# A change to a kernel

A Trainium2 kernel in Tile for eight cores. Each change is traced through the code before it is run; then its result is given, and at the end why.

## The inputs

From the reference program:

~~~python
D_MODEL = 1024
BATCH = 1
SEQ = 1024
DEPTH = 1
SB_HEADS = 8
SB_HEAD_DIM = 128
SB_WIDTH = SB_HEADS * SB_HEAD_DIM
SB_BLOCK = 128
GDN_HEADS = 8
GDN_HEAD_DIM = 128
GDN_WIDTH = GDN_HEADS * GDN_HEAD_DIM
GDN_CONV = 4
GDN_CHUNK = 64
PEER_HEADS = 8
PEER_N_KEYS = 128
PEER_N_EXPERTS = PEER_N_KEYS * PEER_N_KEYS
PEER_D_KEY = 256
PEER_HALF = PEER_D_KEY // 2
PEER_TOPK = 16
PEER_TOKEN_BLOCK = 128
IN_WIDTH = 3 * SB_WIDTH + 3 * GDN_WIDTH + GDN_WIDTH + 2 * GDN_HEADS + 2 * D_MODEL
EPS = 1e-6
kernel_name = "hybrid_stickbreak_gdn_peer_block"
_drawn_inputs = setup_float32
def setup_float32(seed: int = 0) -> dict:
    key = jax.random.key(0)
    ks = jax.random.split(key, 20)
    f32 = jnp.float32
    nrm = lambda k, shape, scale: jax.random.normal(k, shape, f32) * scale
    gain = lambda k, shape: 1.0 + 0.02 * jax.random.normal(k, shape, f32)
    dt = jnp.exp(jax.random.uniform(ks[7], (DEPTH, GDN_HEADS), f32, np.log(1e-3), np.log(1e-1)))
    return {
        "x": jax.random.normal(ks[0], (BATCH, SEQ, D_MODEL), f32),
        "mix_norm_w": gain(ks[1], (DEPTH, D_MODEL)),
        "w_in": nrm(ks[2], (DEPTH, D_MODEL, IN_WIDTH), D_MODEL ** -0.5),
        "sb_q_norm_w": gain(ks[3], (DEPTH, SB_HEAD_DIM)),
        "sb_k_norm_w": gain(ks[4], (DEPTH, SB_HEAD_DIM)),
        "gdn_conv_w": nrm(ks[5], (DEPTH, GDN_CONV, 3 * GDN_WIDTH), GDN_CONV ** -0.5),
        "gdn_a_log": jnp.log(jax.random.uniform(ks[6], (DEPTH, GDN_HEADS), f32, 1.0, 16.0)),
        "gdn_dt_bias": dt + jnp.log(-jnp.expm1(-dt)),
        "gdn_out_norm_w": gain(ks[8], (DEPTH, GDN_HEAD_DIM)),
        "w_branch_sb": nrm(ks[9], (DEPTH, SB_WIDTH, D_MODEL), SB_WIDTH ** -0.5),
        "w_branch_gdn": nrm(ks[10], (DEPTH, GDN_WIDTH, D_MODEL), GDN_WIDTH ** -0.5),
        "w_out": nrm(ks[11], (DEPTH, D_MODEL, D_MODEL), D_MODEL ** -0.5),
        "ffn_norm_w": gain(ks[12], (DEPTH, D_MODEL)),
        "peer_w_q": nrm(ks[13], (DEPTH, D_MODEL, PEER_HEADS * PEER_D_KEY), D_MODEL ** -0.5),
        "peer_keys1": nrm(ks[14], (DEPTH, PEER_HEADS, PEER_N_KEYS, PEER_HALF), PEER_HALF ** -0.5),
        "peer_keys2": nrm(ks[15], (DEPTH, PEER_HEADS, PEER_N_KEYS, PEER_HALF), PEER_HALF ** -0.5),
        "peer_u": nrm(ks[16], (DEPTH, PEER_N_EXPERTS, D_MODEL), D_MODEL ** -0.5),
        "peer_v": nrm(ks[17], (DEPTH, PEER_N_EXPERTS, D_MODEL), PEER_TOPK ** -0.5),
    }
def setup_float32(seed=0):
    import zlib
    import numpy as np
    out = dict(_drawn_inputs(seed))
    spreads = {}
    factors = {'mix_norm_w': 2.896,
     'sb_q_norm_w': 7.777,
     'sb_k_norm_w': 7.49,
     'gdn_out_norm_w': 4.96,
     'ffn_norm_w': 24.874}
    for name, (base, spread) in spreads.items():
        noise = np.random.default_rng([zlib.crc32(name.encode()), seed]).standard_normal(out[name].shape)
        drawn = base * np.exp(spread * noise) if base else spread * noise
        out[name] = __import__('jax').numpy.asarray(drawn.astype(out[name].dtype))
    for name, factor in factors.items():
        out[name] = (out[name] * factor).astype(out[name].dtype)
    return out
def setup_inputs():
    return {k: jnp.asarray(v).astype(jnp.bfloat16) for k, v in setup_float32(0).items()}
~~~

## The kernel

This version passes the check below. Parts that the changes do not touch are left out, as marked.

~~~python
import numpy as np
import ml_dtypes
import concourse.bass as bass
import concourse.tile as tile
from concourse import mybir
from contextlib import ExitStack
F32 = mybir.dt.float32
F32R = mybir.dt.float32r
BF = mybir.dt.bfloat16
I32 = mybir.dt.int32
U32 = mybir.dt.uint32
A = mybir.ActivationFunctionType
# ... lines 13 to 15 left out
S = 1024
D = 1024
P = 128
C = 128
NCH = 8
# ... lines 21 to 23 left out
NCAND = 50
# ... lines 25 to 43 left out
class Region:
    def __init__(self, mem, lo, hi):
        self.mem, self.at, self.hi, self.rings = mem, lo * 1024, hi * 1024, {}
# ... lines 47 to 49 left out
        self.at = (o + n + 31) // 32 * 32
        assert self.at <= self.hi, (self.at, self.hi)
        return o
    def tile(self, shape, dt, name, tag=None, ring=1):
        key = tag or name
        if key not in self.rings:
            self.rings[key] = [[self.take(shape, dt) for _ in range(ring)], 0]
# ... lines 57 to 59 left out
        return self.mem.tile(shape, dt, name=name, tag=f"{name}_{o}", offset=o)
def kernel(tc, ins, outs, dbg=None):
    nc = tc.nc
    out = outs[0]
    pid = nc.partition_id()
    def dump(name, ap):
        if dbg is not None and name in dbg:
            nc.gpsimd.dma_start(out=dbg[name][tuple(slice(None) for _ in ap.shape)], in_=ap)
    with ExitStack() as top:
        mem = top.enter_context(tc.sbuf_pool(name="mem", bufs=1))
        ps = top.enter_context(tc.psum_pool(name="ps", bufs=8))
        R = lambda lo, hi: Region(mem, lo, hi)
        def bank(dt=F32, n=512):
            return ps.tile([P, n], dt, name="bk", tag="bk")
# ... lines 74 to 78 left out
        H = lambda hf: slice(hf * 512, hf * 512 + 512)
        ck = lambda ap: ap.rearrange("p (c t) -> p c t", t=C)
# ... lines 81 to 85 left out
        WSC = R(126, 152)
# ... lines 87 to 96 left out
        def load_w(off):
            raw = WSC.tile([P, 8, P], BF, "wraw", ring=3)
            nc.sync.dma_start(out=raw[:], in_=ins["w_in"][0, :, bass.ds(pid * P + off, P)].rearrange("(k p) c -> p k c", p=P))
# ... lines 100 to 114 left out
        for i, nm in enumerate(("gdn_a_log", "gdn_dt_bias")):
            nc.gpsimd.dma_start(out=ad_r[:, i:i + 1], in_=ins[nm][0:1, 0:1].to_broadcast([P, 1]), allow_slow_non_contiguous=True)
        for j in range(3):
            nc.gpsimd.dma_start(out=smr[8 + 4 * j:12 + 4 * j, :], in_=ins["gdn_conv_w"][0, :, bass.ds(pid * P + j * 1024, P)])
# ... lines 119 to 123 left out
        onesr = P0.tile([P, P], F32R, "onesr")
        nonesr = P0.tile([P, P], F32R, "nonesr")
        idf, idb = cf[:, 0, :], cb[:, 0, :]
# ... lines 127 to 129 left out
        one = P0.tile([P, 1], F32, "one")
# ... lines 131 to 133 left out
        xoT = P0.tile([P, 8, P], BF, "xoT")
# ... lines 135 to 137 left out
        qn = PR.tile([P, S], F32R, "qn")
        kn = PR.tile([P, S], F32R, "kn")
        vn = PR.tile([P, 8, P], BF, "vn")
        gqk = PR.tile([P, NCH, 2, C], F32R, "gqk")
        gv = PR.tile([P, S], F32R, "gv")
        zr = PR.tile([P, S], F32, "zr")
        gc = PR.tile([P, S], F32, "gc")
        beta = PR.tile([P, S], F32, "beta")
        nc.scalar.preload_act_table_set(LNEXP)
        XT = R(94, 126)
        xT = XT.tile([P, 8, S], F32R, "xT")
        LG = R(62, 94)
        MS = R(198, 206)
        ssq = P0.tile([P, 8], F32, "ssq")
        rs = P0.tile([P, 8], F32, "rs")
        rsb = MS.tile([P, S], F32, "rsb")
        nc.gpsimd.tensor_copy(cf[:, 0, :], idb)
        sm, sm2 = P0.tile([P, 8], F32, "sm"), P0.tile([P, 24], F32, "sm2")
        mw, cw = sm[:], sm2[:, 0:12].rearrange("p (j i) -> p j i", j=3)
        fw, qw, kw_, gow = sm2[:, 12:20], sm2[:, 20:21], sm2[:, 21:22], sm2[:, 22:23]
        ad = P0.tile([P, 2], F32, "ad")
        ab = P0.tile([P, 8, 2], BF, "ab")
        def load_x(t, on_act):
            b = bank(BF, 1024)
            for k in range(8):
                nc.tensor.transpose(b[:, k * P:(k + 1) * P], xr[t][:, k * P:(k + 1) * P], idb)
            (nc.scalar.copy if on_act else nc.vector.tensor_copy)(xT[:, :, t * P:(t + 1) * P], b[:].rearrange("p (k c) -> p k c", k=8))
        def sq_x(t):
            jk = WSC.tile([P, D], BF, "jk")
            nc.scalar.activation(out=jk[:], in_=xr[t][:], func=A.Square, accum_out=ssq[:, t:t + 1])
        def rs_of(hf):
            s4 = slice(hf * 4, hf * 4 + 4)
            nc.scalar.activation(out=rs[:, s4], in_=ssq[:, s4], func=A.Ln, scale=1.0 / D, bias=eps[:])
            nc.scalar.activation(out=rs[:, s4], in_=rs[:, s4], func=A.Exp, scale=-0.5)
        def rsb_of(hf):
            b = bank()
            for i in range(4):
                nc.tensor.matmul(b[:, i * P:(i + 1) * P], lhsT=rs[:, hf * 4 + i:hf * 4 + i + 1].to_broadcast([P, P]), rhs=idf, start=True, stop=True)
            nc.scalar.copy(rsb[:, H(hf)], b[:])
        def project(w, hf):
            b = bank()
            for k in range(8):
                nc.tensor.matmul(b[:], lhsT=w[:, k, :], rhs=xT[:, k, H(hf)], start=(k == 0), stop=(k == 7))
            return b
        def project_part(b, w, hf, ks):
            for k in ks:
                nc.tensor.matmul(b[:], lhsT=w[:, k, :], rhs=xT[:, k, H(hf)], start=(k == 0), stop=(k == 7))
        def conv_diag(j):
            dg = GP.tile([P, 4, P], F32R, "dg", ring=2)
            nc.gpsimd.tensor_tensor(out=dg[:], in0=idf.unsqueeze(1).to_broadcast([P, 4, P]), in1=cw[:, j, :].unsqueeze(2).to_broadcast([P, 4, P]), op=ALU.mult)
            return dg
        def scaled_w(off, pieces=1):
# ... lines 190 to 192 left out
            for i in range(pieces):
                kk = slice(i * n, i * n + n)
                nc.gpsimd.tensor_tensor(out=w[:, kk], in0=raw[:, kk], in1=mw[:, kk].unsqueeze(2).to_broadcast([P, n, P]), op=ALU.mult)
# ... lines 196 to 200 left out
        HT = R(24, 28)
# ... lines 202 to 204 left out
        hTf = WSC.tile([P, 8, P], F32, "hTf")
        hTh = HT.tile([P, 8, P], BF, "hTh")
        ev = lambda dst, hf, b: nc.vector.tensor_tensor(out=dst, in0=b[:], in1=rsb[:, H(hf)], op=ALU.mult)
# ... lines 208 to 211 left out
        def ev_pad(gp, hf, b):
            ev(gp[:, 4 + hf * 512:4 + hf * 512 + 512], hf, b)
# ... lines 214 to 224 left out
        gk0 = project(wk, 0)
        vpid = nc.vector.snap(pid)
        nc.vector.tensor_copy(ab[:, :, 0:1], ab16[:, :, bass.ds(vpid + 8, 1)])
        nc.vector.tensor_copy(ab[:, :, 1:2], ab16[:, :, bass.ds(vpid, 1)])
        wab = WSC.tile([P, 8, P], F32R, "wsc", ring=3)
        for i in range(2):
            nc.gpsimd.tensor_tensor(out=wab[:, :, i * 64:(i + 1) * 64], in0=ab[:, :, i:i + 1].to_broadcast([P, 8, 64]), in1=mw.unsqueeze(2).to_broadcast([P, 8, 64]), op=ALU.mult)
# ... lines 232 to 239 left out
        gab0 = project(wab, 0)
# ... lines 241 to 249 left out
        ev(ga[:, H(0)], 0, gab0)
        gk1 = project(wk, 1)
        rsb_of(1)
        gab1 = project(wab, 1)
        ev_pad(gp_k, 1, gk1)
        ev(ga[:, H(1)], 1, gab1)
# ... lines 256 to 258 left out
        nc.scalar.activation(out=ge[:], in_=ga[:], func=A.Abs)
        nc.scalar.activation(out=ge[:], in_=ge[:], func=A.Exp, scale=-1.0)
        nc.scalar.activation(out=ge[:], in_=ge[:], func=A.Ln, bias=one[:])
        nc.scalar.activation(out=nega[:], in_=ad[:, 0:1], func=A.Exp)
        def conv(j, gp, dg, sl):
            for hf in range(2):
# ... lines 265 to 267 left out
                nc.scalar.activation(out=sl[:, H(hf)], in_=b[:], func=A.Silu)
        sl1, sl0 = LG.tile([P, S], F32, "sl1"), LG.tile([P, S], F32, "sl0")
        gsil = {1: sl1, 0: sl0}
        gp_q = padded()
        for hf in range(2):
            ev_pad(gp_q, hf, project(wq_, hf))
        wv_ = scaled_w(order[2])
        dg_q = conv_diag(0)
        lo, hi = slice(0, 64), slice(64, 128)
        nc.vector.scalar_tensor_tensor(out=ge[hi, :], in0=ga[hi, :], scalar=0.0, in1=ge[hi, :], op0=ALU.min, op1=ALU.subtract)
        nc.scalar.activation(out=G[hi, :], in_=ge[hi, :], func=A.Exp)
        nc.vector.scalar_tensor_tensor(out=ge[lo, :], in0=ga[lo, :], scalar=0.0, in1=ge[lo, :], op0=ALU.max, op1=ALU.add)
        nc.vector.tensor_scalar(out=nega[:], in0=nega[:], scalar1=-1.0, scalar2=None, op0=ALU.mult)
        nc.vector.tensor_scalar(out=G[lo, :], in0=ge[lo, :], scalar1=nega[lo, 0:1], scalar2=None, op0=ALU.mult)
        conv(1, gp_k, dg_k, sl1)
        rst = MS.tile([P, S], BF, "rst")
        nc.gpsimd.memset(rst[:], 1.0)
        nc.gpsimd.memset(ck(rst[:])[:, :, 0:1], 0.0)
        nc.vector.tensor_copy(cf[:, 1:4], cb[:, 1:4, :])
        nc.vector.tensor_copy(selr[:], cf[:, 1:3, :])
        nc.vector.tensor_copy(onesr[:], onesb)
        nc.vector.tensor_copy(nonesr[:], nones)
        gp_v = padded()
        for hf in range(2):
            ev_pad(gp_v, hf, project(wv_, hf))
        w_sbq = scaled_w(order[3])
        dg_v = conv_diag(2)
        conv(0, gp_q, dg_q, sl0)
        qraw, kraw = [LG.tile([P, S], F32, "qraw", ring=2) for _ in range(2)]
        vT = MS.tile([P, S], BF, "vT")
        def sb_ev(raw, w):
            for hf in range(2):
                ev(raw[:, H(hf)], hf, project(w, hf))
        for hf in range(2):
            b = bank()
            nc.tensor.matmul(b[:], lhsT=selr[:, 0, :], rhs=G[:, H(hf)], start=True, stop=True)
            nc.vector.tensor_tensor_scan(out=gc[:, H(hf)], data0=rst[:, H(hf)], data1=b[:], initial=0.0, op0=ALU.mult, op1=ALU.add)
            b = bank()
            nc.tensor.matmul(b[:], lhsT=selr[:, 1, :], rhs=G[:, H(hf)], start=True, stop=True)
            nc.vector.tensor_copy(beta[:, H(hf)], b[:])
        PB = R(152, 198)
        cols = PB.tile([P, 4, 8], F32, "cols")
        gb = PB.tile([16, C], F32, "gb")
        nc.sync.dma_start(out=gb[0:8, :], in_=gc[0:1, :])
        nc.sync.dma_start(out=gb[8:16, :], in_=beta[0:1, :])
        sb_ev(qraw, w_sbq)
        conv(2, gp_v, dg_v, gv)
        nc.scalar.preload_act_table_set(LNEXP)
        def norm_sq(src, on_pool=False):
            sq = LG.tile([P, S], F32R, "sq", ring=2)
            if on_pool:
                nc.gpsimd.tensor_tensor(out=sq[:], in0=src, in1=src, op=ALU.mult)
            else:
                nc.scalar.activation(out=sq[:], in_=src, func=A.Square)
            return sq
        def norm(sq, src, dst, wcol, scale_in, view=lambda a: a):
            bs = [bank(), bank()]
            for hf in range(2):
                nc.tensor.matmul(bs[hf][:], lhsT=onesr[:], rhs=sq[:, H(hf)], start=True, stop=True)
            norm_tail(bs, src, dst, wcol, scale_in, view)
        def norm_r(bs, scale_in):
            r = norm_ln(bs, scale_in)
            nc.scalar.activation(out=r[:], in_=r[:], func=A.Exp, scale=-0.5)
            return r
        def norm_ln(bs, scale_in):
            r = LG.tile([P, S], F32, "rr", ring=2)
            for hf in range(2):
                nc.scalar.activation(out=r[:, H(hf)], in_=bs[hf][:], func=A.Ln, scale=scale_in, bias=eps[:])
            return r
        def norm_tail(bs, src, dst, wcol, scale_in, view=lambda a: a):
            r = norm_r(bs, scale_in)
            nc.vector.scalar_tensor_tensor(out=dst, in0=view(src), scalar=wcol, in1=view(r[:]), op0=ALU.mult, op1=ALU.mult)
        DT = PB.tile([P, 8, C], F32, "DT")
        egr = PB.tile([P, 8, C], F32, "egr")
        qe = PB.tile([P, 8, C], F32R, "qe")
        sq_k = norm_sq(sl1[:])
        sq_q = norm_sq(sl0[:], True)
        w_sbk = scaled_w(order[4])
        b = bank()
        nc.tensor.transpose(b[:, 0:16], gb[:], idf[0:16, 0:16])
        nc.vector.tensor_copy(cols[:, 0:2, :], b[:, 0:16].rearrange("p (a c) -> p a c", a=2))
# ... lines 349 to 356 stand in the diff
        DTb = PB.tile([P, 8, C], F32, "DTb")
        nc.vector.tensor_tensor(out=DTb[:], in0=DT[:], in1=ck(beta[:]), op=ALU.mult)
# ... lines 359 to 400 stand in the diff
                nat.append(bank())
            for i in range(2):
                c = c2 * 2 + i
                nc.tensor.matmul(nat[0][:, i * 256:i * 256 + P], lhsT=gqk[:, c, 0, :], rhs=idr, start=True, stop=True)
                nc.tensor.matmul(nat[0][:, i * 256 + P:(i + 1) * 256], lhsT=gv[:, c * C:(c + 1) * C], rhs=idr, start=True, stop=True)
        kk = lambda i: nat[0][:, i * 256:i * 256 + P]
        def nat_dve(c2):
            for i in range(2):
                c = c2 * 2 + i
                nc.vector.tensor_scalar(out=kbe[:, c, :], in0=kk(i), scalar1=cols[:, 2, c:c + 1], scalar2=None, op0=ALU.mult)
                nc.vector.tensor_scalar(out=vb[:, c, :], in0=nat[0][:, i * 256 + P:(i + 1) * 256], scalar1=cols[:, 1, c:c + 1], scalar2=None, op0=ALU.mult)
        def nat_act(c2):
            for i in range(2):
                c = c2 * 2 + i
                nc.scalar.mul(out=kwt[:, c, :], in_=kk(i), mul=DT[:, c, C - 1:C])
        PBS, MS2 = R(126, 152), R(198, 206)
        osb = PBS.tile([P, S], BF, "osb")
        geo = lambda c, j: (max(512 * c, P * j), 512 * (c + 1) - max(512 * c, P * j))
        sbs, zs_, obs, as_ = {}, {}, {}, {}
        def z_mm(c, j):
            t0, n = geo(c, j)
            z = zs_[c, j] = bank()
            nc.tensor.matmul(z[:, :n], lhsT=kn[:, j * P:(j + 1) * P], rhs=qn[:, t0:t0 + n], start=True, stop=True)
        def z_clip(c, j):
            t0, n = geo(c, j)
            zc = PBS.tile([P, 512], F32R, "zc", ring=4)
            nc.vector.tensor_scalar(out=zc[:, :n], in0=zs_[c, j][:, :n], scalar1=40.0, scalar2=None, op0=ALU.min)
            zs_[c, j] = zc
        def z_logs(c, j):
            t0, n = geo(c, j)
            zc = zs_[c, j]
            e = MS2.tile([P, 512], F32, "sbe", ring=2)
            sp = PBS.tile([P, 512], F32R, "sp", ring=4)
            nc.scalar.activation(out=e[:, :n], in_=zc[:, :n].bitcast(F32), func=A.Exp)
            nc.scalar.activation(out=sp[:, :n], in_=e[:, :n], func=A.Ln, bias=one[:])
            sp = sp[:, :n]
            if t0 == P * j:
                nc.gpsimd.tensor_tensor(out=sp[:, :P], in0=sp[:, :P].bitcast(F32), in1=m_strict, op=ALU.mult)
            sbs[c, j] = (sp, zc[:, :n])
            if j:
                tl = tails[c, j - 1] = PBS.tile([P, 512], F32R, "tl", ring=4)
                if j == 4 * c + 3:
                    nc.gpsimd.tensor_copy(tl[:, :n], sp.bitcast(F32))
                else:
                    nn = geo(c, j + 1)[1]
                    nc.gpsimd.tensor_tensor(out=tl[:, n - nn:n], in0=sp[:, n - nn:n].bitcast(F32), in1=tails[c, j][:, :nn].bitcast(F32), op=ALU.add)
                    if nn < n:
                        nc.gpsimd.tensor_copy(tl[:, :n - nn], sp[:, :n - nn].bitcast(F32))
        tails = {}
        idr, ntri = selr[:, 0, :], selr[:, 1, :]
        nc.vector.tensor_copy(idr, idb)
        nc.vector.tensor_copy(ntri, cb[:, 4, :])
        def p_sum(c, j):
            nj = 4 * c + 4
            t0, n = geo(c, j)
            sp, zc = sbs[c, j]
            pb = bank()
            nc.tensor.matmul(pb[:, :n], lhsT=idr, rhs=zc, start=True, stop=False)
            nc.tensor.matmul(pb[:, :n], lhsT=ntri, rhs=sp, start=False, stop=(j == nj - 1))
            if j < nj - 1:
                tt, nn = geo(c, j + 1)
                nc.tensor.matmul(pb[:, tt - t0:n], lhsT=nonesr[:], rhs=tails[c, j][:, :nn], start=False, stop=True)
            a = as_[c, j] = MS2.tile([P, 512], BF, "sba", ring=3)
            nc.scalar.activation(out=a[:, :n], in_=pb[:, :n], func=A.Exp)
            if t0 == P * j:
                nc.gpsimd.tensor_tensor(out=a[:, :P], in0=a[:, :P], in1=m_strict, op=ALU.mult)
        def p_out(c, j):
            nj = 4 * c + 4
            if j == nj - 1:
                obs[c] = bank()
            t0, n = geo(c, j)
            nc.tensor.matmul(obs[c][:, t0 - 512 * c:], lhsT=vn[:, j, :], rhs=as_[c, j][:, :n], start=(j == nj - 1), stop=(j == 0), skip_group_check=True)
            if j == 0:
                (nc.scalar.copy if c else nc.vector.tensor_copy)(osb[:, H(c)], obs[c][:])
        elast = PB.tile([P, 8, 1], F32, "elast")
        tps, ttps, Ts, TTs = {}, {}, {}, {}
        flat = lambda t: t[:].rearrange("p c t -> p (c t)")
        def solve_init(g):
            nl0 = PB.tile([P, 4, C], BF, f"nl{g}")
            nc.vector.tensor_tensor(out=nl0[:], in0=nlt[:, g * 4:g * 4 + 4, :], in1=lmask(0).unsqueeze(1).to_broadcast([P, 4, C]), op=ALU.mult)
            TTs[g] = PB.tile([P, 4, C], BF, f"TT{g}", ring=2)
            nc.vector.tensor_tensor(out=TTs[g][:], in0=nl0[:], in1=idb.unsqueeze(1).to_broadcast([P, 4, C]), op=ALU.add)
            tps[g], ttps[g] = bank(), bank()
            for i in range(4):
                nc.tensor.matmul(tps[g][:, i * C:(i + 1) * C], lhsT=TTs[g][:, i, :], rhs=idb, start=(i == 0), stop=True, skip_group_check=True)
            nc.tensor.matmul(ttps[g][:], lhsT=idb, rhs=flat(TTs[g]), start=True, stop=True, skip_group_check=True)
            Ts[g] = PB.tile([P, 4, C], BF, f"T{g}")
            nc.scalar.copy(flat(Ts[g]), tps[g][:])
        WGS = [R(62, 70), R(78, 86), R(70, 78)]
        wgs = []
        def load_gates():
            n = len(wgs)
            if n < 4:
# ... lines 494 to 501 stand in the diff
        urs = []
        def u_load(ring):
            j = len(urs)
            if j < 16:
# ... lines 506 to 514 stand in the diff
                b = bank(BF, 1024)
                for k in range(8):
                    nc.tensor.transpose(b[:, k * P:(k + 1) * P], urs[j][:, k * P:(k + 1) * P], idb)
                dst, src = uTs[j // 8][:, :, (j % 8) * P:(j % 8 + 1) * P], b[:].rearrange("p (k e) -> p k e", k=8)
                if eng == "both":
                    nc.scalar.copy(dst[:, 0:4], src[:, 0:4])
                    nc.vector.tensor_copy(dst[:, 4:8], src[:, 4:8])
                elif eng == "act" or (eng is None and j % 2):
                    nc.scalar.copy(dst, src)
                else:
                    nc.vector.tensor_copy(dst, src)
            u_done[0] += m
        gate_mm = [(n, i, k) for n in range(4) for i in range(4) for k in range(8)]
        gbk = {}
        def gate_sigmoid(n):
            g_ = sgT[:, n * 4:n * 4 + 4, :]
            nc.vector.tensor_scalar(out=g_, in0=g_, scalar1=1e18, scalar2=None, op0=ALU.min)
            nc.scalar.activation(out=g_, in_=g_, func=A.Ln, bias=one[:])
            nc.scalar.activation(out=g_, in_=g_, func=A.Exp, scale=-1.0)
        def gates(m):
            for _ in range(min(m, len(gate_mm))):
                n, i, k = gate_mm.pop(0)
                if (i, k) == (0, 0):
                    gbk[n] = bank()
                nc.tensor.matmul(gbk[n][:, i * P:(i + 1) * P], lhsT=wgs[n][:, k, i * P:(i + 1) * P], rhs=hTh[:, k, :], start=(k == 0), stop=(k == 7))
# ... lines 540 to 558 stand in the diff
            if sums:
                p_sum(*sums.pop(0))
        def do_out():
            if len(outs_) > len(sums) + (1 if sums else 0):
                p_out(*outs_.pop(0))
        apb = []
        for l in range(1, 7):
            if l == 6:
                TTf = PB.tile([P, 8, C], F32R, "TTf", tag="DTb")
                nkc = PB.tile([P, 8, C], F32R, "nkc", tag="egr")
            Aa = {}
            for g in range(2):
                if l == 1:
                    apb.append(bank())
                for i in range(4):
                    nc.tensor.matmul(apb[g][:, i * C:(i + 1) * C], lhsT=nlt[:, g * 4 + i, :], rhs=Ts[g][:, i, :], start=(i == 0), stop=True, skip_group_check=True)
# ... lines 575 to 588 stand in the diff
                        nc.tensor.matmul(tps[g][:, i * C:(i + 1) * C], lhsT=TTs[g][:, i, :], rhs=Aa[g][:, i, :], start=False, stop=True, skip_group_check=True)
                    Ts[g] = PB.tile([P, 4, C], BF, f"T{g}")
# ... lines 591 to 603 stand in the diff
                    z_mm(*k)
                if l == 6:
                    for g in range(2):
                        nc.vector.tensor_copy(TTf[:, g * 4:g * 4 + 4, :].rearrange("p c t -> p (c t)"), ttps[g][:])
                for k in zz:
                    z_clip(*k)
                if l == 6:
                    for g in range(2):
                        b = bank()
                        for i in range(4):
                            c = g * 4 + i
                            nc.tensor.matmul(b[:, i * C:(i + 1) * C], lhsT=kbe[:, c, :], rhs=TTf[:, c, :], start=True, stop=True)
# ... lines 616 to 644 stand in the diff
            for nm in ("w_branch_sb", "w_branch_gdn"):
                wb.append(WBR.tile([P, 8, D], BF, nm))
                wload(nc.sync, wb[-1][:], nm)
        wload = lambda eng, dst, name: eng.dma_start(out=dst, in_=ins[name][0].rearrange("(k p) c -> p k c", p=P))
        zs1 = [k for k in zl if k[0]]
        def do_z():
            if zs1:
                k = zs1.pop(0)
                z_mm(*k)
                z_clip(*k)
                z_logs(*k)
        for _ in range(4):
            u_load(4)
        WOA, WOR = R(188, 196), R(126, 146)
        wo_ = [WOA.tile([P, 4, D], BF, "woa")]
        w_o = ins["w_out"][0].rearrange("(k p) c -> p k c", p=P)
        nc.sync.dma_start(out=wo_[0][:], in_=w_o[:, 0:4])
        do_sum()
        do_z()
        do_sum()
        do_z()
        oT = PB.tile([P, S], F32, "oT", tag="DT")
        sq = PR.tile([P, S], F32R, "sqo", tag="gc")
        r = PR.tile([P, S], F32, "ro", tag="beta")
        og = PB.tile([P, 2, S], BF, "og", tag="kbe")
        su = PR.tile([P, S], F32, "su", tag="gv")
        def z_silu(hf):
            nc.vector.tensor_scalar(out=su[:, H(hf)], in0=zr[:, H(hf)], scalar1=-1.0, scalar2=40.0, op0=ALU.mult, op1=ALU.min)
            nc.scalar.activation(out=su[:, H(hf)], in_=su[:, H(hf)], func=A.Exp)
            nc.scalar.activation(out=su[:, H(hf)], in_=su[:, H(hf)], func=A.Ln, bias=one[:])
        def gdn_sq(h):
            nc.scalar.activation(out=sq[:, h], in_=oT[:, h], func=A.Square)
        def gdn_var(h):
            n = h.stop - h.start
            b = bank()
            nc.tensor.matmul(b[:, :n], lhsT=onesr[:], rhs=sq[:, h], start=True, stop=True)
            nc.scalar.activation(out=r[:, h], in_=b[:, :n], func=A.Ln, scale=1.0 / P, bias=eps[:])
        def gdn_scale(h):
            nc.vector.scalar_tensor_tensor(out=r[:, h], in0=r[:, h], scalar=-0.5, in1=su[:, h], op0=ALU.mult, op1=ALU.subtract)
            nc.scalar.activation(out=r[:, h], in_=r[:, h], func=A.Exp)
        def gdn_prod(h):
            nc.vector.tensor_tensor(out=r[:, h], in0=r[:, h], in1=zr[:, h], op=ALU.mult)
            nc.vector.scalar_tensor_tensor(out=oT[:, h], in0=oT[:, h], scalar=gow, in1=r[:, h], op0=ALU.mult, op1=ALU.mult)
        def gdn_split(h):
            nc.scalar.copy(og[:, 0, h], oT[:, h])
            nc.vector.tensor_tensor(out=og[:, 1, h], in0=oT[:, h], in1=og[:, 0, h], op=ALU.subtract)
        st = None
        s1, s2, s3 = slice(0, 512), slice(512, 768), slice(768, 1024)
        for c in range(8):
            vbk = bank()
            nc.tensor.matmul(vbk[:, :P], lhsT=TTf[:, c, :], rhs=vb[:, c, :], start=True, stop=(c == 0))
            do_out()
            if c:
                nc.tensor.matmul(vbk[:, :P], lhsT=nkc[:, c, :], rhs=st[:], start=False, stop=True)
            if c == 7:
                gdn_var(s2)
            gates(6)
            vnew = PB.tile([P, P], F32R, "vnew", ring=2)
            nc.vector.tensor_copy(vnew[:], vbk[:, :P])
            if c == 7:
                gdn_scale(s2)
            ob = bank()
            if c:
                nc.tensor.matmul(ob[:, :C], lhsT=st[:], rhs=qe[:, c, :], start=True, stop=False)
            do_sum()
            if c < 7:
                sb_ = bank()
                nc.tensor.matmul(sb_[:, :P], lhsT=kwt[:, c, :], rhs=vnew[:], start=True, stop=True)
                st2 = MS2.tile([P, P], F32R, "st2", ring=2)
                if c:
                    nc.vector.scalar_tensor_tensor(out=st2[:], in0=st[:].bitcast(F32), scalar=elast[:, c, :], in1=sb_[:, :P], op0=ALU.mult, op1=ALU.add)
                else:
                    nc.vector.tensor_copy(st2[:], sb_[:, :P])
            nc.tensor.matmul(ob[:, :C], lhsT=vnew[:], rhs=att[:, c, :], start=(c == 0), stop=True)
            nc.scalar.copy(oT[:, c * C:(c + 1) * C], ob[:, :C])
            if c < 7:
                if c in (0, 1, 6):
                    do_sum()
                do_z()
                gates(6)
                do_out()
            if c == 3:
                gates(128)
# ... lines 728 to 751 left out
        gdn_split(slice(0, 768))
# ... lines 753 to 763 left out
        for _ in range(4):
            u_load(4)
# ... lines 766 to 788 left out
        for src, w, parts in ((0, wb[0], 1), (1, wb[1], 2)):
# ... lines 790 to 793 left out
            for g in range(2):
# ... lines 795 to 801 left out
                ks = slice(g * 4, g * 4 + 4)
                bv = b[:].rearrange("p (k t) -> p k t", k=4)
                if src == 0:
                    nc.vector.tensor_tensor(out=mT[:, ks, :], in0=bv, in1=sgT[:, ks, :], op=ALU.mult)
                else:
                    t_ = PD1.tile([P, 4, P], F32, "mt", tag=f"mt{g}")
                    nc.vector.tensor_tensor(out=t_[:], in0=bv, in1=sgT[:, 8 + g * 4:12 + g * 4, :], op=ALU.mult)
# ... lines 809 to 814 left out
        for g in range(2):
# ... lines 816 to 821 left out
            ks = slice(g * 4, g * 4 + 4)
            nc.vector.tensor_tensor(out=x2T[:, ks, :], in0=b[:].rearrange("p (k t) -> p k t", k=4), in1=xoT[:, ks, :], op=ALU.add)
            nc.scalar.activation(out=sq2[:, ks, :], in_=x2T[:, ks, :], func=A.Square)
# ... lines 825 to 829 left out
        nc.scalar.activation(out=rs2[:], in_=b[:, :P], func=A.Ln, scale=1.0 / D, bias=eps[:])
        nc.scalar.activation(out=rs2[:], in_=rs2[:], func=A.Exp, scale=-0.5)
        x2w = PD1.tile([P, 8, P], F32, "x2w", tag="mT")
        hh = PD1.tile([P, 2, 8, 64], BF, "hh")
        nc.vector.tensor_tensor(out=x2w[:], in0=x2T[:], in1=fw.unsqueeze(2).to_broadcast([P, 8, P]), op=ALU.mult)
        for sd in range(2):
            b3 = bank(BF, 1024)
            for h in range(8):
                nc.tensor.transpose(b3[:, h * P:(h + 1) * P], krs[sd][:, h, :], idb)
# ... lines 839 to 841 left out
        rsf = lambda f: rs2[:, f * 64:(f + 1) * 64].unsqueeze(1).to_broadcast([P, 8, 64])
# ... lines 843 to 871 left out
        def act_tile(f, j):
# ... lines 873 to 875 left out
            nc.scalar.activation(out=GA[:, j, f].rearrange("p r t -> p (r t)"), in_=b[:], func=A.Gelu)
# ... lines 877 to 880 left out
        TK = R(126, 142)
# ... lines 882 to 897 left out
        for (i0, ni, nj) in HYPER:
            for eng, src, dst in ((nc.vector, vv, cand), (nc.gpsimd, idx[:], pay)):
                d = dst[:, :, o:o + ni * nj].rearrange("p h (i j) -> p h i j", i=ni)
                eng.tensor_tensor(out=d, in0=src[:, :, 0, i0:i0 + ni].unsqueeze(3).to_broadcast([P, 8, ni, nj]),
                                  in1=src[:, :, 1, 0:nj].unsqueeze(2).to_broadcast([P, 8, ni, nj]), op=ALU.add)
            o += ni * nj
        topv = TK.tile([P, 8, 16], F32, "topv")
        for h in range(8):
            c2 = TK.tile([P, NCAND], F32, "c2", ring=2)
            nc.vector.max(out=topv[:, h, 0:8], in_=cand[:, h, :])
            nc.vector.match_replace(out=c2[:], in_to_replace=topv[:, h, 0:8], in_values=cand[:, h, :], imm_value=-3e38)
            nc.vector.max(out=topv[:, h, 8:16], in_=c2[:])
        bc = lambda ap: ap.to_broadcast([P, 8, NCAND])
# ... lines 911 to 914 left out
        nc.scalar.activation(out=gt[:], in_=gt[:], func=A.Exp)
# ... lines 916 to 919 left out
        nc.vector.tensor_tensor(out=gt[:], in0=gt[:], in1=bc(zs[:].unsqueeze(2)), op=ALU.mult)
# ... lines 921 to 928 left out
        for f, g_ in ((0, g1), (1, g0)):
# ... lines 930 to 932 left out
            for h in range(8):
                c2 = TK.tile([P, NCAND], F32, "c2", ring=2)
                nc.vector.max(out=ex[:, f, h, 0:8], in_=key[:, h, :])
                nc.vector.match_replace(out=c2[:], in_to_replace=ex[:, f, h, 0:8], in_values=key[:, h, :], imm_value=-1.0)
                nc.vector.max(out=ex[:, f, h, 8:16], in_=c2[:])
# ... lines 938 to 971 left out
        def onehots(u):
            tq = slice(u * 16, u * 16 + 16)
            oh = [OHR.tile([P, P, 16], BF, f"oh{e}", ring=2) for e in range(2)]
            for e in range(2):
                nc.vector.tensor_tensor(out=oh[e][:], in0=iot[:], in1=eT[:, e, tq].unsqueeze(1).to_broadcast([P, P, 16]), op=ALU.is_equal)
            nc.vector.tensor_tensor(out=oh[0][:], in0=oh[0][:], in1=eT[:, 2, tq].unsqueeze(1).to_broadcast([P, P, 16]), op=ALU.mult)
# ... lines 978 to 1010 left out
        def finish(prec, q, k0, nk):
            b = bank()
            n = nk * 32
            for r_ in range(8):
                nc.tensor.matmul(b[:, 0:n], lhsT=idb, rhs=prec[:, r_].rearrange("p k t -> p (k t)"), start=(r_ == 0), stop=(r_ == 7))
# ... lines 1016 to 1018 left out
            for k in range(nk):
                nc.tensor.transpose(b[0:32, k * P:(k + 1) * P], fo[:, k, :], idb)
# ... lines 1021 to 1027 left out
        def some_acts():
            for _ in range(2):
# ... lines 1030 to 1050 left out
        half = [FR.tile([P, 4, 256], BF, "part", ring=2) for _ in range(2)]
# ... lines 1052 to 1059 left out
~~~

## The check

Each version is built for the chip and then run in the instruction-level simulator with its race detector on. The run must end, and the outputs must be finite and agree with the reference within bounds. A version can fail by a data race, a semaphore race, a deadlock, NaN or inf, wrong values, a read of memory that it has not written, or a refusal by the build. The simulator fills memory that was never written with NaN and refuses most reads of bytes that still belong to an earlier tile. Tile gives a tile its slot at its first write; tiles of one tag take their slots in the order in which the code first writes them, while other ready work may be reordered; a deadlock over slots is found when the kernel is built.

## Change 1, to the kernel above

~~~diff
--- before.py
+++ after.py
@@ -349,8 +349,6 @@
         for c in range(8):
             nc.vector.tensor_scalar(out=DT[:, c, :], in0=gc[:, c * C:(c + 1) * C], scalar1=cols[:, 0, c:c + 1], scalar2=0.0, op0=ALU.subtract, op1=ALU.min)
         sb_ev(kraw, w_sbk)
-        nc.vector.tensor_copy(xoT[:], xT[:, :, bass.ds(vpid * P, P)].bitcast(F32))
-        nc.vector.tensor_tensor(out=hTf[:], in0=xoT[:], in1=rsb[:, bass.ds(vpid * P, P)].unsqueeze(1).to_broadcast([P, 8, P]), op=ALU.mult)
         norm(sq_k, sl1[:], gqk[:, :, 0, :], 1.0, 1.0, ck)
         w_sbv = scaled_w(order[5])
         nc.scalar.activation(out=DT[:], in_=DT[:], func=A.Exp)
@@ -359,42 +357,37 @@
         bs = [bank(), bank()]
         for hf in range(2):
             nc.tensor.matmul(bs[hf][:], lhsT=onesr[:], rhs=sq_q[:, H(hf)], start=True, stop=True)
+        r_gq = norm_ln(bs, 1.0)
         sq_q = norm_sq(qraw[:], True)
         wz = scaled_w(order[6])
-        nc.gpsimd.tensor_tensor(out=hTh[:], in0=hTf[:], in1=mw.unsqueeze(2).to_broadcast([P, 8, P]), op=ALU.mult)
         nc.gpsimd.tensor_tensor(out=DT[:], in0=DT[:], in1=cf[:, 3, :].unsqueeze(1).to_broadcast([P, 8, C]), op=ALU.mult)
+        sq_k = norm_sq(kraw[:])
         bv0 = project(w_sbv, 0)
         bq = [bank(), bank()]
         for hf in range(2):
             nc.tensor.matmul(bq[hf][:], lhsT=onesr[:], rhs=sq_q[:, H(hf)], start=True, stop=True)
-        bv1 = project(w_sbv, 1)
-        ev(vT[:, H(0)], 0, bv0)
-        norm_tail(bs, sl0[:], gqk[:, :, 1, :], P ** -0.5, 1.0, ck)
-        ev(vT[:, H(1)], 1, bv1)
-        nc.scalar.activation(out=cols[:, 3, :], in_=cols[:, 0, :], func=A.Exp)
-        nc.vector.tensor_tensor(out=cols[:, 2, :], in0=cols[:, 1, :], in1=cols[:, 3, :], op=ALU.mult)
-        sq_k = norm_sq(kraw[:])
         qws = P0.tile([P, 1], F32, "qws")
-        nc.vector.tensor_scalar(out=qws[:], in0=qw, scalar1=P ** -0.5, scalar2=kw_, op0=ALU.mult, op1=ALU.mult)
         att = PB.tile([P, 8, C], F32R, "att")
         nlt = PB.tile([P, 8, C], BF, "nlt")
         kbe = PB.tile([P, 8, P], F32R, "kbe")
         kwt = PB.tile([P, 8, P], F32R, "kwt")
         vb = PB.tile([P, 8, P], F32R, "vb")
-        pair = {}
-        def gdn_pair(c2):
-            b = pair[c2] = bank()
-            for i in range(2):
-                c = c2 * 2 + i
-                nc.tensor.matmul(b[:, i * 256:(i + 1) * 256], lhsT=gqk[:, c, 0, :], rhs=gqk[:, c, :, :], start=True, stop=True)
-        def gdn_nlt(c2):
-            cs = slice(c2 * 2, c2 * 2 + 2)
-            bv = pair[c2][:].rearrange("p (c q t) -> p c q t", c=2, q=2)
-            nc.vector.scalar_tensor_tensor(out=nlt[:, cs, :], in0=bv[:, :, 0, :], scalar=-1.0, in1=DTb[:, cs, :], op0=ALU.mult, op1=ALU.mult)
-        def gdn_att(c2):
-            cs = slice(c2 * 2, c2 * 2 + 2)
-            bv = pair[c2][:].rearrange("p (c q t) -> p c q t", c=2, q=2)
-            nc.vector.tensor_tensor(out=att[:, cs, :], in0=bv[:, :, 1, :], in1=DT[:, cs, :], op=ALU.mult)
+        pair, kq = {}, {}
+        def gdn_pair(g):
+            b = pair[g] = bank()
+            for i in range(4):
+                c = g * 4 + i
+                nc.tensor.matmul(b[:, i * C:(i + 1) * C], lhsT=gqk[:, c, 0, :], rhs=gqk[:, c, 0, :], start=True, stop=True)
+        def gdn_nlt(g):
+            cs = slice(g * 4, g * 4 + 4)
+            nc.vector.scalar_tensor_tensor(out=nlt[:, cs, :], in0=ck(pair[g][:]), scalar=-1.0, in1=DTb[:, cs, :], op0=ALU.mult, op1=ALU.mult)
+        def gdn_att(g):
+            cs = slice(g * 4, g * 4 + 4)
+            b = bank()
+            for i in range(4):
+                c = g * 4 + i
+                nc.tensor.matmul(b[:, i * C:(i + 1) * C], lhsT=gqk[:, c, 0, :], rhs=gqk[:, c, 1, :], start=True, stop=True)
+            nc.vector.tensor_tensor(out=att[:, cs, :], in0=ck(b[:]), in1=DT[:, cs, :], op=ALU.mult)
         nat = []
         def nat_mm(c2):
             if not nat:
@@ -494,8 +487,6 @@
                 wg = WGS[n % 3].tile([P, 8, 512], BF, "wg")
                 nc.sync.dma_start(out=wg[:], in_=ins["w_in"][0, :, 7184 + n * 512:7184 + (n + 1) * 512].rearrange("(k p) c -> p k c", p=P))
                 wgs.append(wg)
-        for n in range(2):
-            load_gates()
         U = R(94, 126)
         uTs = [U.tile([P, 8, 1024], BF, "uT0")]
         UR, UR2, UR3 = R(110, 126), R(38, 46), R(198, 206)
@@ -506,9 +497,6 @@
                 ur = (UR if j < 8 else UR2 if j < 12 else UR3).tile([P, D], BF, "ur", ring=ring)
                 nc.sync.dma_start(out=ur[:], in_=ins["peer_u"][0, j * P:(j + 1) * P, :])
                 urs.append(ur)
-        for _ in range(8):
-            u_load(8)
-        load_gates()
         u_done = [0]
         def u_steps(m, eng=None):
             for j in range(u_done[0], u_done[0] + m):
@@ -540,19 +528,26 @@
                 if (i, k) == (3, 7):
                     load_gates()
                     nc.scalar.activation(out=sgT[:, n * 4:n * 4 + 4, :].rearrange("p a t -> p (a t)"), in_=gbk[n][:], func=A.Exp, scale=-1.0)
-        bz = project(wz, 0)
-        r_q = norm_r(bq, 1.0 / P)
-        for c2 in range(4):
-            gdn_pair(c2)
+        for g in range(2):
+            gdn_pair(g)
+        bv1 = project(w_sbv, 1)
         gdn_nlt(0)
+        r_q = norm_ln(bq, 1.0 / P)
+        solve_init(0)
+        nc.scalar.activation(out=r_gq[:], in_=r_gq[:], func=A.Exp, scale=-0.5)
+        for n in range(2):
+            load_gates()
+        for _ in range(8):
+            u_load(8)
+        load_gates()
         gdn_nlt(1)
-        solve_init(0)
-        ev(zr[:, H(0)], 0, bz)
-        gdn_nlt(2)
-        gdn_nlt(3)
+        bz = bank()
+        project_part(bz, wz, 0, range(0, 4))
         solve_init(1)
-        gdn_att(0)
-        gdn_att(1)
+        ev(vT[:, H(0)], 0, bv0)
+        nc.gpsimd.tensor_copy(xoT[:], xT[:, :, bass.ds(pid * P, P)].bitcast(F32))
+        nc.gpsimd.tensor_tensor(out=hTf[:], in0=xoT[:], in1=rsb[:, bass.ds(pid * P, P)].unsqueeze(1).to_broadcast([P, 8, P]), op=ALU.mult)
+        nc.gpsimd.tensor_tensor(out=hTh[:], in0=hTf[:], in1=mw.unsqueeze(2).to_broadcast([P, 8, P]), op=ALU.mult)
         zl = [(c, j) for c in range(2) for j in reversed(range(4 * c + 4))]
         sums, outs_ = list(zl), list(zl)
         def do_sum():
@@ -575,14 +570,13 @@
                 Aa[g] = PB.tile([P, 4, C], BF, f"Aa{g}")
                 nc.vector.tensor_tensor(out=Aa[g][:], in0=ck(apb[g][:]), in1=lmask(l).unsqueeze(1).to_broadcast([P, 4, C]), op=ALU.mult)
             if l == 1:
-                gdn_att(2)
-                gdn_att(3)
-                bz = bank()
-                project_part(bz, wz, 1, range(0, 4))
+                project_part(bz, wz, 0, range(4, 8))
+            elif l == 2:
+                project_part(bz, wz, 1, range(4, 8))
             else:
                 gates(8)
-            if 1 < l < 6:
-                nat_mm(l - 2)
+            if l > 2:
+                nat_mm(l - 3)
             for g in range(2):
                 if l < 6:
                     for i in range(4):
@@ -591,13 +585,45 @@
                     nc.scalar.copy(flat(Ts[g]), tps[g][:])
                 for i in range(4):
                     nc.tensor.matmul(ttps[g][:, i * C:(i + 1) * C], lhsT=Aa[g][:, i, :], rhs=TTs[g][:, i, :], start=False, stop=True, skip_group_check=True)
-            if 1 < l < 6:
-                nat_dve(l - 2)
-                nat_act(l - 2)
+            if 2 < l < 6:
+                gates(8)
+            if l > 2:
+                nat_dve(l - 3)
+                nat_act(l - 3)
             if l < 6:
                 for g in range(2):
                     TTs[g] = PB.tile([P, 4, C], BF, f"TT{g}", ring=2)
                     nc.scalar.copy(flat(TTs[g]), ttps[g][:])
+            if l == 1:
+                ev(vT[:, H(1)], 1, bv1)
+                nc.vector.scalar_tensor_tensor(out=gqk[:, :, 1, :], in0=ck(sl0[:]), scalar=P ** -0.5, in1=ck(r_gq[:]), op0=ALU.mult, op1=ALU.mult)
+                ev(zr[:, H(0)], 0, bz)
+                nc.scalar.activation(out=r_q[:], in_=r_q[:], func=A.Exp, scale=-0.5)
+                nc.scalar.activation(out=cols[:, 3, :], in_=cols[:, 0, :], func=A.Exp)
+                nc.gpsimd.tensor_tensor(out=qn[:], in0=qraw[:], in1=r_q[:], op=ALU.mult)
+                bz = bank()
+                project_part(bz, wz, 1, range(0, 4))
+            if l == 2:
+                ev(zr[:, H(1)], 1, bz)
+                gdn_att(0)
+                gdn_att(1)
+                bn = [bank(), bank()]
+                for hf in range(2):
+                    nc.tensor.matmul(bn[hf][:], lhsT=onesr[:], rhs=sq_k[:, H(hf)], start=True, stop=True)
+                r_k = norm_ln(bn, 1.0 / P)
+                b = bank(BF, 1024)
+                for j in range(8):
+                    nc.tensor.transpose(b[:, j * P:(j + 1) * P], vT[:, j * P:(j + 1) * P], idb)
+                nc.vector.tensor_copy(vn[:], b[:].rearrange("p (j d) -> p j d", j=8))
+                nc.vector.tensor_tensor(out=cols[:, 2, :], in0=cols[:, 1, :], in1=cols[:, 3, :], op=ALU.mult)
+                nc.vector.tensor_scalar(out=qws[:], in0=qw, scalar1=P ** -0.5, scalar2=kw_, op0=ALU.mult, op1=ALU.mult)
+            if l == 3:
+                nc.scalar.activation(out=r_k[:], in_=r_k[:], func=A.Exp, scale=-0.5)
+            if l == 4:
+                nc.vector.scalar_tensor_tensor(out=kn[:], in0=kraw[:], scalar=qws[:], in1=r_k[:], op0=ALU.mult, op1=ALU.mult)
+                nc.scalar.activation(out=egr[:], in_=ck(gc[:]), func=A.Exp)
+                nc.gpsimd.tensor_tensor(out=qe[:], in0=gqk[:, :, 1, :].bitcast(F32), in1=egr[:], op=ALU.mult)
+                nc.gpsimd.tensor_copy(elast[:], egr[:, :, C - 1:C])
             if l > 4:
                 zz = zl[2 * l - 10:2 * l - 8]
                 for k in zz:
@@ -616,29 +642,8 @@
                         nc.scalar.mul(out=nkc[:, g * 4:g * 4 + 4, :].rearrange("p c t -> p (c t)"), in_=b[:], mul=-1.0)
                 for k in zz:
                     z_logs(*k)
-            if l == 1:
-                project_part(bz, wz, 1, range(4, 8))
-                ev(zr[:, H(1)], 1, bz)
-                bn = [bank(), bank()]
-                for hf in range(2):
-                    nc.tensor.matmul(bn[hf][:], lhsT=onesr[:], rhs=sq_k[:, H(hf)], start=True, stop=True)
-                r_k = norm_ln(bn, 1.0 / P)
-                b = bank(BF, 1024)
-                for j in range(8):
-                    nc.tensor.transpose(b[:, j * P:(j + 1) * P], vT[:, j * P:(j + 1) * P], idb)
-                nc.vector.tensor_copy(vn[:], b[:].rearrange("p (j d) -> p j d", j=8))
-                nc.gpsimd.tensor_tensor(out=qn[:], in0=qraw[:], in1=r_q[:], op=ALU.mult)
-                nc.gpsimd.tensor_scalar(out=qn[:], in0=qn[:].bitcast(F32), scalar1=qws[:], scalar2=None, op0=ALU.mult)
-            else:
-                gates(8)
-            if l == 2:
-                nc.scalar.activation(out=r_k[:], in_=r_k[:], func=A.Exp, scale=-0.5)
-                nc.gpsimd.tensor_tensor(out=kn[:], in0=kraw[:], in1=r_k[:], op=ALU.mult)
-            if l == 3:
-                nc.scalar.activation(out=egr[:], in_=ck(gc[:]), func=A.Exp)
-                nc.gpsimd.tensor_tensor(out=qe[:], in0=gqk[:, :, 1, :].bitcast(F32), in1=egr[:], op=ALU.mult)
-            if l == 4:
-                nc.vector.tensor_copy(elast[:], egr[:, :, C - 1:C])
+            if l == 6:
+                gates(16)
         WBR = R(62, 94)
         wb = []
         def load_branches():
~~~

### Trace

1. The diff hunk by hunk.
- Hunk 1 removes the DVE writes of `xoT` and `hTf`.
- Hunk 2 makes `r_gq` from `norm_ln(bs, 1.0)` (ring `rr`) and moves `sq_k` of `kraw` earlier. It moves `bv1`, the `vT` copies and the `cols` and `qws` work later. `gdn_pair` becomes 2 banks of k·k, and `gdn_att` takes its own bank.
- Hunks 3 and 4 move the `load_gates` and `u_load` calls later (regions 62–86 and 110–126).
- Hunk 5 is the new pre-loop order: pairs, `bv1`, solves, `bz`, and Pool writes of `xoT`, `hTf`, `hTh`.
- Hunks 6 to 8 shift `nat`, `gates` and the `wz` halves among l = 1..6. `qn`, `kn`, `egr`, `qe` and `elast` are re-sited, and `qws` now scales `kn`.

2. `xoT`, `hTf`, `hTh`. Is the Pool form legal? It reads `xT[:, :, bass.ds(pid * P, P)]` and `rsb[...]`, both SBUF, and writes SBUF; the rule against GpSimd touching PSUM is not involved. `vpid` is the DVE's snapped value; the Pool lines use `pid`, the form already in the gpsimd DMA `bass.ds(pid * P + j * 1024, P)`. Each Pool operation works on its own partitions, and Tile places the semaphores. `xT` and both halves of `rsb` are written long before. `hTh` is first read by `gates(8)` at l = 3, after the pre-loop write in code order. What else lies at 24–28 is in omitted lines.

3. LG overlaps. LG is 62–94 in 4 KiB pieces: `sl1` 62, `sl0` 66, `qraw` 70, `kraw` 74, `sq` 78 and 82, `rr` 86 and 90. `wg` 0 covers 62–70, `wg` 1 covers 78–86, `wg` 2 covers 70–78. Does a `wg` DMA land on live data? It is coded before the reads of `sl0` (l = 1), `sq_k` (l = 2) and `kraw` (l = 4). A tile takes its slot at its first write, and a release depends on all accessors of the old tile, so each DMA waits for those reads. Could that wait be circular? `wg` 0 is read from l = 3, `wg` 1 from gate 32 (l = 5) and `wg` 2 from gate 64 (l = 6). None of `sl0`, `sq_k`, `kraw` has a reader that needs a gate result. No cycle forms.

4. `UR` at 110–126 and `uT0` at 94–110 lie over `xT`. The last `xT` reads are `project_part(bz, wz, 1, range(4, 8))` at l = 2 and the Pool copy of `xoT`. Neither needs a `ur` tile, so the eight loads simply start later.

5. Ring `rr`, two slots: the k norm takes slot 0, `r_gq` slot 1, `r_q` slot 0, `r_k` slot 1. `r_k` is written at l = 2; `r_gq` is last read at l = 1 by the `gqk[:, :, 1, :]` line. `r_q` needs the k norm's tile, whose last read is in `norm`, earlier. Ring `sq`: `sq_k` of `kraw` takes slot 1 after the `bs` matmuls, which read that slot's old tile. Both rings turn over in code order.

6. PSUM, 8 slots of tag `bk`, first written in code order. Before the pairs, `bs` goes at `norm_ln`. Then `bv0`, `bq` (2), `pair` (2) and `bv1` make 6. `tps[0]` and `ttps[0]` make 8 even if `bq` is still held. `bz` needs one back: `norm_ln(bq)` and `gdn_nlt(0)` depend only on earlier work. After `gdn_nlt(1)` the live set is `bv0, bv1, tps0, ttps0, bz`, which is 5; `solve_init(1)` makes 7; `ev(vT[:, H(0)]...)` leaves 6; `apb` makes 8 at l = 1. Nothing else is allocated before `ev(vT[:, H(1)], 1, bv1)` frees one, and the second `bz` takes it.

7. l = 2: six held (`tps`, `ttps`, `apb`) plus `bz`. `ev(zr[:, H(1)], 1, bz)` frees it; two `gdn_att` banks come and go by DVE; `bn` makes 8 and goes at `norm_ln`; the transpose bank goes at the `vn` copy.

8. l = 3 and 4: six plus `gbk[0]` plus `nat` is exactly 8, with no further allocation. The gate counts are 16, then 32, so `gbk[0]` closes at the end of l = 4.

9. l = 5: `gbk[1]` opens. Is there room for two `z_mm` banks, now that `nat` lives until l = 6? The last `tps` use is `nc.scalar.copy(flat(Ts[g]), tps[g][:])`, inside `if l < 6`, so both go at l = 5 before the z code. Live are `ttps` 2, `apb` 2, `nat`, `gbk[1]`: 6, and the two z banks make 8. Both are freed by `z_clip`.

10. l = 6: gates reach 56; `nat_mm(3)` reuses the same bank and `nat_dve`/`nat_act` end it; `apb` ends at the `Aa` product. The z and `nkc` banks then fit. `gates(16)` closes n = 1 at 64 and opens n = 2 with `wgs[2]`, which is in the list. The total is 72 of 128; `gates(128)` at c = 3 drains the rest.

11. Values. The removed `qn` scaling by `qws` returns in `kn = kraw * qws * r_k`; both are per partition d, which `z_mm` contracts, so z is unchanged. `qws` is written at l = 2 and read at l = 4. `kn` is read first at l = 5. `gqk` q is written at l = 1, and read by `gdn_att` (l = 2) and `qe` (l = 4). `r_gq` gets its Exp before the loop. `cols[:, 3]` is written at l = 1, `cols[:, 2]` at l = 2, first used by `nat_dve(0)` at l = 3. `kbe` for c2 = 3 is written at l = 6 ahead of the `kbe` by `TTf` matmul. The att matmul keeps the operands k and q, and `DT` is masked by Pool earlier.

12. Each `bz` half is an eight-step accumulation, `start` at k = 0 and `stop` at k = 7, split over two places. Could another group's `first_mm` clear its bits? The Trainium skill's PSUM page limits the clear to the same bank, and a live tile owns its bank, so the partial sum stays intact.

13. Re-used bytes. `nkc` takes `egr`'s bytes at l = 6; `elast`, the last reader, is at l = 4. `TTf` takes `DTb`'s, last read in `gdn_nlt(1)`. `sbe` and `zc` at l = 5 follow the last `rsb`, `vT` and `wz` reads at l = 2.

14. DVE operands: `gdn_nlt`, `gdn_att` and `ev` have one PSUM input each, within the limit of at most one PSUM tensor input.

15. Weighing: no fault was found. The riskiest points are the full PSUM at l = 5, closed by the last `tps` read under `if l < 6`, and the Pool slice by `pid`, supported by the earlier gpsimd use of `pid`. The forecast is a pass.

Verdict before the run: it passes the check (chance of passing: 82 in 100).

### Result

The version passed the check.

## Why change 1 passed

A near version deadlocked:

~~~text
concourse.bass_interp.DeadlockException: Deadlock detected!
Tile bk_876 (needed by I-877, InstMatmult from kernel.py::389) is waiting for a slot of tag 'bk' (without tag= or offset=, a tile's tag is its name) of pool 'ps' (bufs=8); all of that tag's slots are held by bk_638, bk_639, bk_680, bk_681, bk_693, bk_700, bk_824, bk_833.
Tile wg_668 (needed by I-669, InstDMACopy from kernel.py::488) is waiting for a slot of tag 'wg_71680' of pool 'mem' (bufs=1); live tiles on the bytes of that tag's free slots: qraw_468.
If the tiles on a line above must be live at the same time, raise bufs= for their tag or give some of them another tag.
[cut]
~~~

From that version to this one:

~~~diff
--- before.py
+++ after.py
@@ -607,4 +607,5 @@
                 ev(zr[:, H(1)], 1, bz)
                 gdn_att(0)
+                gdn_att(1)
                 bn = [bank(), bank()]
                 for hf in range(2):
@@ -618,5 +619,4 @@
                 nc.vector.tensor_scalar(out=qws[:], in0=qw, scalar1=P ** -0.5, scalar2=kw_, op0=ALU.mult, op1=ALU.mult)
             if l == 3:
-                gdn_att(1)
                 nc.scalar.activation(out=r_k[:], in_=r_k[:], func=A.Exp, scale=-0.5)
             if l == 4:
~~~

The place nearest to breaking is PSUM tag `bk` at l = 3. Both `tps`, both `ttps`, both `apb`, `gbk[0]` (opened by `gates(8)`) and `nat[0]` (opened by `nat_mm(l - 3)`) fill all 8 slots. Printed order keeps `gbk[0]` until gate 32, in the second `gates(8)` of l = 4, and `nat[0]` until l = 6.

The passing version calls `gdn_att(1)` under `if l == 2:`, after `ev(zr[:, H(1)], 1, bz)`. There only six banks are held for long, and each `b = bank()` goes back after its DVE product.

The near version put `gdn_att(1)` under `if l == 3:`. Its message shows exactly that: `bk_876`, needed by a matmul, waits while eight `bk` tiles are held. The message gives no variable names, but it places the matmul at `kernel.py::389`. Counted from the header `+357` of change 1's second hunk, that line is the matmul in `gdn_att`, and the near version differs only from line 607 on. So `bk_876` is `gdn_att`'s bank, and the printed order gives the eight above as the tiles held. The second line fits a consequence: the `wg` tile at 71680 bytes (70 KiB) waits for `qraw_468`, likely `kraw`, whose last reader, `kn` at l = 4, comes after the stuck call.

The rule comes from the check's text and the message: a tile takes its slot at its first write, and here none of the `bufs=8` slots is free. The build stops there, so no program reaches a chip.

The trace in hindsight. Step 8 decided it: "exactly 8, with no further allocation" at l = 3 and 4 is precisely the margin that the near version's ninth bank breaks. Steps 6, 7, 9 and 10 recount correctly: 8 at l = 1, 8 with `bn` at l = 2, 8 with the two z banks at l = 5, and gates at 16, 32, 48, 56 and 72.



Step 2 left the bytes at 24–28 to omitted lines, and inferred the Pool slice by `pid` from a gpsimd DMA, which is a different kind of instruction. The pass settles both for the build and simulator; no run on a chip is shown.

To carry over. When a bank-using helper moves between unrolled trips, count at its new place every PSUM tile still awaiting its last read, including banks that span trips such as `gbk` and `nat`, against `bufs`.
